# A change to a kernel

A Trainium2 kernel in Tile. Each change is traced through the code before it is run; then its result is given, and at the end why.

## The inputs

From the reference program:

~~~python
D_MODEL = 1024
BATCH = 1
SEQ = 2048
DEPTH = 1
CONV_CH = 512
CONV_WIDTH = 31
N_HEADS = 8
N_KV_HEADS = 2
HEAD_DIM = 64
WINDOW = 128
ATTN_BLOCK = 128
N_GROUPS = 4
EXPERTS_PER_GROUP = 8
N_EXPERTS = N_GROUPS * EXPERTS_PER_GROUP
EXPERT_TOP_K = 2
D_FF_EXPERT = 512
MOE_BLOCK = 128
NORM_EPS = 1e-6
Q_DIM = N_HEADS * HEAD_DIM
KV_DIM = N_KV_HEADS * HEAD_DIM
IN_COLS = 2 * CONV_CH + Q_DIM + 2 * KV_DIM + 2 * D_MODEL
kernel_name = "hybrid_conv_swa_sink_alibi_hiermoe"
_drawn_inputs = setup_inputs
def setup_inputs(seed: int = 0) -> dict:
    key = jax.random.key(seed)
    ks = jax.random.split(key, 24)
    f32 = jnp.float32
    def nrm(k, shape, scale):
        return jax.random.normal(k, shape, f32) * scale
    L = DEPTH
    return {
        "x": jax.random.normal(ks[0], (BATCH, SEQ, D_MODEL), f32),
        "g_mix": 1.0 + nrm(ks[1], (L, D_MODEL), 0.02),
        "w_in": nrm(ks[2], (L, D_MODEL, IN_COLS), D_MODEL ** -0.5),
        "w_dw": nrm(ks[3], (L, CONV_WIDTH, 1, CONV_CH), CONV_WIDTH ** -0.5),
        "b_dw": nrm(ks[4], (L, CONV_CH), 0.02),
        "ln_conv_g": 1.0 + nrm(ks[5], (L, CONV_CH), 0.02),
        "ln_conv_b": nrm(ks[6], (L, CONV_CH), 0.02),
        "sinks": nrm(ks[7], (L, N_HEADS), 0.5),
        "w_conv_out": nrm(ks[8], (L, CONV_CH, D_MODEL), CONV_CH ** -0.5),
        "w_attn_out": nrm(ks[9], (L, Q_DIM, D_MODEL), Q_DIM ** -0.5),
        "w_out": nrm(ks[10], (L, D_MODEL, D_MODEL), D_MODEL ** -0.5),
        "g_ffn": 1.0 + nrm(ks[11], (L, D_MODEL), 0.02),
        "w_group": nrm(ks[12], (L, D_MODEL, N_GROUPS), D_MODEL ** -0.5),
        "b_group": nrm(ks[13], (L, N_GROUPS), 0.01),
        "w_expert": nrm(ks[14], (L, D_MODEL, N_EXPERTS), D_MODEL ** -0.5),
        "b_expert": nrm(ks[15], (L, N_EXPERTS), 0.01),
        "w_gate": nrm(ks[16], (L, N_EXPERTS, D_MODEL, D_FF_EXPERT), D_MODEL ** -0.5),
        "w_up": nrm(ks[17], (L, N_EXPERTS, D_MODEL, D_FF_EXPERT), D_MODEL ** -0.5),
        "w_down": nrm(ks[18], (L, N_EXPERTS, D_FF_EXPERT, D_MODEL), D_FF_EXPERT ** -0.5),
        "g_final": 1.0 + nrm(ks[19], (D_MODEL,), 0.02),
    }
def setup_inputs(seed=0):
    import zlib
    import numpy as np
    out = dict(_drawn_inputs(seed))
    spreads = {}
    factors = {'g_mix': 3.146,
     'ln_conv_g': 10.199,
     'ln_conv_b': 11.262,
     'sinks': 37.742,
     'b_group': 24.378,
     'b_expert': 18.337,
     'g_final': 8.059,
     'b_dw': 6.489,
     'g_ffn': 4.526}
    for name, (base, spread) in spreads.items():
        noise = np.random.default_rng([zlib.crc32(name.encode()), seed]).standard_normal(out[name].shape)
        drawn = base * np.exp(spread * noise) if base else spread * noise
        out[name] = __import__('jax').numpy.asarray(drawn.astype(out[name].dtype))
    for name, factor in factors.items():
        out[name] = (out[name] * factor).astype(out[name].dtype)
    return out
~~~

## The kernel

This version passes the check below. Parts that the changes do not touch are left out, as marked.

~~~python
from contextlib import ExitStack
import concourse.bass as bass
import concourse.tile as tile
from concourse import mybir
from concourse._compat import with_exitstack
from concourse.masks import make_identity
F32 = mybir.dt.float32
F32R = mybir.dt.float32r
BF16 = mybir.dt.bfloat16
I32 = mybir.dt.int32
AF = mybir.ActivationFunctionType
OP = mybir.AluOpType
AX = mybir.AxisListType
ENG = mybir.EngineType
PSUM = bass.MemoryType.PSUM
T, D = 2048, 1024
CC, CW = 512, 31
NH, HD, WIN = 8, 64, 128
NG, EG, NE = 4, 8, 32
FF = 512
# ... lines 21 to 26 stand in the diff
NBMAX = T // 128
KD = D // 128
BIG = 1.0e30
def _f(ap):
    return ap.bitcast(F32)
def rsqrt(nc, pool, x, shape, scale, tag):
    V = nc.vector
    v = pool.tile(shape, F32, name=tag + "v")
    V.tensor_scalar(v, x, scale, EPS, op0=OP.mult, op1=OP.add)
    r = pool.tile(shape, F32, name=tag + "r")
    nc.scalar.activation(r, v, AF.Sqrt)
    V.reciprocal(r, r)
    V.tensor_tensor(v, v, r, OP.mult)
    V.tensor_tensor(v, v, r, OP.mult)
    V.tensor_scalar(v, v, -0.5, 1.5, op0=OP.mult, op1=OP.add)
    V.tensor_tensor(r, r, v, OP.mult)
    return r
class Dense:
    def __init__(self, tc, ctx, con, a, d):
        self.tc, self.nc, self.con, self.a, self.d = tc, tc.nc, con, a, d
        ec = ctx.enter_context
        self.xn = ec(tc.tile_pool(name="xn", bufs=1))
        self.gm = ec(tc.tile_pool(name="gm", bufs=24))
        self.raw = ec(tc.tile_pool(name="draw", bufs=3))
        self.whi = ec(tc.tile_pool(name="dwhi", bufs=3))
        self.wlo = ec(tc.tile_pool(name="dwlo", bufs=3))
        self.wk = ec(tc.tile_pool(name="dwk", bufs=1))
        self.sm = ec(tc.tile_pool(name="dsm", bufs=2))
        self.ps = ec(tc.tile_pool(name="dps", bufs=1, space=PSUM))
        wk = self.wk
        self.hist = wk.tile([128, 4, CW - 1], F32, name="hist")
        self.nc.vector.memset(self.hist, 0.0)
        self.khi, self.klo, self.vhi, self.vlo = [
            wk.tile([128, 128 + TC], F32R, name=n) for n in ("khi", "klo", "vhi", "vlo")]
        self.xhi, self.xlo = [self.xn.tile([128, KD, TC], F32R, name=n) for n in ("xhi", "xlo")]
        self.qhi, self.qlo = [wk.tile([128, 4, TC], F32R, name=n) for n in ("qhi", "qlo")]
    def unit(self, dt=F32):
        return self.gm.tile([128, CW - 1 + TC], dt, name="gm")
    def scratch(self):
        return self.wk.tile([128, TC], F32, name="sg", bufs=3)
    def mm(self):
        return self.ps.tile([128, 512], F32, name="mm", bufs=4)
    def tp(self):
        return self.ps.tile([128, 512], F32, name="tp", bufs=2)
# ... lines 71 to 87 stand in the diff
            (wh, wl), (xh, xl) = ws[k], xs[k]
            for i, (w, x) in enumerate(((wh, xh), (wh, xl), (wl, xh))):
# ... lines 90 to 136 stand in the diff
                next(self.bg[0])
# ... lines 138 to 172 stand in the diff
        self.acc.append(a)
        nc.vector.tensor_scalar(a, v[:, 0:TC], con.cw[:, t, 0:1], con.cw[:, t, CW:CW + 1], op0=OP.mult, op1=OP.add)
        yield
# ... lines 176 to 193 stand in the diff
        nc.scalar.activation(t2, rs, AF.Square)
# ... lines 195 to 317 stand in the diff
            nc.sync.dma_start(self.d.h[rows, :], hs[i])
            sq = self.scratch().bitcast(BF16)
            nc.scalar.activation(sq, hs[i], AF.Square, accum_out=ss[:, i:i + 1])
        rs = self.rstd(ss, NT, D)
        for i in range(NT):
# ... lines 323 to 350 stand in the diff
        def t(name, *s, dt=F32):
            return sm.tile([128, NT] + list(s), dt, name=name, bufs=1)
        def bc(ap, n):
            return ap.unsqueeze(2).to_broadcast([128, NT, n])
        def io(ap, n):
            return ap[:, 0:n].unsqueeze(1).to_broadcast([128, NT, n])
        def argmax(x, n, tag):
            mx = t(tag + "m")
            V.tensor_reduce(mx, x, AX.X, OP.max)
            eq = t(tag + "q", n)
            V.tensor_tensor(eq, x, bc(mx, n), OP.is_equal)
            V.tensor_tensor(eq, eq, io(con.iom, n), OP.mult)
            ix = t(tag + "i")
            V.tensor_reduce(ix, eq, AX.X, OP.min)
# ... lines 365 to 367 left out
        gl = L[:, :, 0:NG]
# ... lines 369 to 371 left out
        nc.scalar.activation(gs, gs, AF.Exp)
        pg = t("pg")
        V.tensor_reduce(pg, gs, AX.X, OP.add)
        V.reciprocal(pg, pg)
        em = t("em", NG, EG)
        el = L[:, :, NG:].rearrange("p i (g e) -> p i g e", e=EG)
        for i in range(NT):
            V.tensor_tensor(em[:, i], el[:, i], goh[:, i, :].unsqueeze(2).to_broadcast([128, NG, EG]), OP.mult)
        ei = t("ei", EG)
        V.tensor_reduce(ei, em.rearrange("p i g e -> p i e g"), AX.X, OP.add)
        m1, i1, o1 = argmax(ei, EG, "a")
        e2 = t("e2", EG)
        V.scalar_tensor_tensor(e2, o1, -BIG, ei, op0=OP.mult, op1=OP.add)
        m2, i2, _ = argmax(e2, EG, "b")
        ex = t("ex")
        V.tensor_tensor(ex, m2, m1, OP.subtract)
        nc.scalar.activation(ex, ex, AF.Exp)
        r = t("r")
        V.tensor_scalar(r, ex, 1.0, None, op0=OP.add)
        V.reciprocal(r, r)
        V.tensor_tensor(r, r, pg, OP.mult)
# ... lines 393 to 395 left out
        V.tensor_tensor(w[:, :, 1, 1], r, ex, OP.mult)
        nc.gpsimd.iota(ent[:, :, :, 0], pattern=[[128, NT], [0, 2]], base=c * TC, channel_multiplier=1)
        eid = t("eid", 2)
        gb = t("gb")
        V.tensor_scalar(gb, gix, float(EG), float(32 * EG + 32), op0=OP.mult, op1=OP.add)
        V.tensor_tensor(eid[:, :, 0], gb, i1, OP.add)
        V.tensor_tensor(eid[:, :, 1], gb, i2, OP.add)
        oh = t("oh", 2, NE)
        for k in range(2):
            V.tensor_tensor(oh[:, :, k, :], con.io32k.unsqueeze(1).to_broadcast([128, NT, NE]), bc(eid[:, :, k], NE),
                            OP.is_equal)
        A = t("A", NE, dt=BF16)
        V.tensor_tensor(A, oh[:, :, 0, :], oh[:, :, 1, :], OP.add)
        pp = self.tp()
        for i in range(NT):
# ... lines 411 to 414 left out
        o = pp[:, NT * NE:(NT + 1) * NE]
        for i in range(NT):
            nc.tensor.matmul(o, con.one, A[:, i, :], start=i == 0, stop=i == NT - 1)
        pos = t("pos", NE)
        V.tensor_tensor(pos, pp[:, 0:NT * NE].rearrange("p (i e) -> p i e", e=NE),
                        con.run.unsqueeze(1).to_broadcast([128, NT, NE]), OP.add)
        V.tensor_tensor(con.run, con.run, o, OP.add)
        for k in range(2):
            V.tensor_tensor(oh[:, :, k, :], oh[:, :, k, :], pos, OP.mult)
        sp = t("sp", 2)
        V.tensor_reduce(sp, oh, AX.X, OP.add)
# ... lines 426 to 429 left out
        V.tensor_copy(sh, si)
        rw = t("rw", 2)
        V.tensor_scalar(rw, eid, float(NBMAX), None, op0=OP.mult)
        V.scalar_tensor_tensor(rw, sp, float(NE * NBMAX), rw, op0=OP.mult, op1=OP.add)
        V.scalar_tensor_tensor(rw, sh, float(1 - 128 * NE * NBMAX), rw, op0=OP.mult, op1=OP.add)
        ri = t("ri", 2, dt=I32)
        V.tensor_copy(ri, rw)
        for i in range(NT):
            for k in range(2):
                st = nc.gpsimd.indirect_dma_start(
                    out=self.d.slots, out_offset=bass.IndirectOffsetOnAxis(ap=ri[:, i, k:k + 1], axis=0),
                    in_=ent[:, i, k, :], in_offset=None)
                for o in self.d.scat:
# ... lines 443 to 470 stand in the diff
        self.order = dict((i, i) for i in range(FIXED))
        ec = ctx.enter_context
        self.raw = ec(tc.tile_pool(name="raw", bufs=RAW, reuse_waits="tile"))
        self.w = ec(tc.tile_pool(name="w", bufs=WBUF, reuse_waits="tile"))
        wk = self.wk = ec(tc.tile_pool(name="mwk", bufs=1, reuse_waits="tile"))
        self.ps = ec(tc.tile_pool(name="mps", bufs=1, space=PSUM))
        self.W, self.sl, self.code = {}, {}, {}
    def setup(self):
        wk = self.wk
        self.h = wk.tile([128, FF], F32, name="h")
        self.pidx = wk.tile([128, 1], I32, name="pidx")
        self.xb = wk.tile([128, D], F32, name="xb")
        self.xe = wk.tile([128, D], F32, name="xe")
        for t in (self.xb, self.xe):
            self.nc.gpsimd.memset(t, 0.0)
    def split(self, hi, lo, src):
        self.nc.scalar.copy(hi, src)
        self.nc.vector.tensor_sub(lo, src, _f(hi))
# ... lines 489 to 491 left out
    def fetch(self, i, cs):
        out = []
        for c in cs if i < NE else ():
            r = self.raw.tile([128, 1024], F32, name="r")
            if c < KD:
                src = self.of((self.a.w_gate, self.a.w_up)[c % 2], i).rearrange("(k p) c -> p k c", p=128)
                self.nc.sync.dma_start(r.rearrange("p (k c) -> p k c", c=FF), src[:, c // 2 * 2:c // 2 * 2 + 2, :])
            else:
                src = self.of(self.a.w_down, i)
                self.nc.sync.dma_start(r, src[(c - KD) * 128:(c - KD + 1) * 128, :])
            w = self.w.tile([128, 2, 1024], F32R, name="w")
            self.W.setdefault(i, {})[c] = (w[:, 0, :], w[:, 1, :])
            out.append((w, r))
        return out
    def halve(self, ws):
        for w, r in ws:
            self.split(w[:, 0, :], w[:, 1, :], r)
    def load(self, i, cs):
        self.halve(self.fetch(i, cs))
    def load_slots(self, i):
        if i >= NE:
            return
        t = self.wk.tile([128, NBMAX, 2], I32, name="sl", bufs=4)
# ... lines 515 to 528 left out
    def px(self, base):
        return self.ps.tile([128, 512], F32, name="pxb" if base else "pxe", bufs=2)
    def pend_h(self, base):
        nc = self.nc
        ph = self.px(base)
        for f in range(4):
            nc.tensor.transpose(ph[:, f * 128:(f + 1) * 128], self.h[:, f * 128:(f + 1) * 128], self.con.ident)
        hi = self.wk.tile([128, 512], F32R, name="hThi")
        lo = self.wk.tile([128, 512], F32R, name="hTlo")
        self.split(hi, lo, ph)
        return hi, lo
    def down(self, W, hT):
        nc = self.nc
        py = [self.ps.tile([128, 512], F32, name=f"py{s}", bufs=1) for s in range(2)]
        for f in range(4):
            fs = slice(f * 128, (f + 1) * 128)
            whi, wlo = W[KD + f]
            for i, (h, w) in enumerate(((hT[0], whi), (hT[0], wlo), (hT[1], whi))):
# ... lines 547 to 557 left out
    def block(self, e, col, xg, pend, rest=(), mid=None, after=None, base=False):
        nc, con = self.nc, self.con
        tag = "b" if base else "e"
        xhi = self.wk.tile([128, D], F32R, name="xh" + tag)
        xlo = self.wk.tile([128, D], F32R, name="xl" + tag)
        def tx(s):
            pt = self.px(base)
# ... lines 565 to 567 left out
            ss = slice(s * 512, (s + 1) * 512)
            self.split(xhi[:, ss], xlo[:, ss], pt)
        pg = self.ps.tile([128, FF], F32, name="pg", bufs=1)
        pu = self.ps.tile([128, FF], F32, name="pu", bufs=1)
        def gate_up(k0, k1):
            W = self.W[e]
            for x, part in ((xhi, 0), (xhi, 1), (xlo, 0)):
                for k in range(k0, k1):
                    st, sp = k == 0 and x is xhi and part == 0, k == KD - 1 and x is xlo
# ... lines 577 to 590 left out
        py = self.down(pend, hT) if pend is not None else None
# ... lines 592 to 600 left out
    def run(self):
        tc, nc = self.tc, self.nc
        self.load_slots(0)
        self.load_slots(1)
        self.gather(self.col(0, 0)[0], self.xb)
        for e in range(NE):
            v = self.code[e]
            more = v > NE + NE - 1
            for case in tc.Switch({ENG.Pool: more}, 2):
                if case == 1:
                    self.gather(self.col(e, 1)[0], self.xe)
            nxt = []
            def early():
                self.load_slots(e + 2)
                if e + 1 < NE:
                    self.gather(self.col(e + 1, 0)[0], self.xb)
            def after():
                nxt.extend(self.fetch(e + 1, range(AHEAD)))
                for case in tc.Switch({ENG.Activation: more, ENG.DVE: more}, 2):
                    if case == 0:
                        self.halve(nxt)
            self.block(e, self.col(e, 0), self.xb, self.W.get(e - 1), range(AHEAD, 12),
                       early, after, True)
            self.W.pop(e - 1, None)
            self.extra(e, 1, v, nxt)
        self.scatter(self.down(self.W[NE - 1], self.pend_h(True)))
    def extra(self, e, b, v, nxt):
        tc = self.tc
        with tc.If(v > b * NE + NE - 1):
            if b < 4:
                def mid():
# ... lines 632 to 641 left out
def expert_order(tc, pool, con, pt):
# ... lines 643 to 646 left out
    V.scalar_tensor_tensor(kr, con.run, big, con.io32k, op0=OP.mult, op1=OP.add)
# ... lines 648 to 655 left out
    last = float(NE - FIXED - 1)
# ... lines 657 to 666 left out
    V.tensor_scalar(nbf, con.run, 127.0, None, op0=OP.add)
# ... lines 668 to 678 left out
class NS:
    pass
def constants(tc, ctx, a):
    nc = tc.nc
    con = NS()
    p = ctx.enter_context(tc.tile_pool(name="con", bufs=1))
    con.pool = p
    con.ident = p.tile([128, 128], F32, name="ident")
    make_identity(nc, con.ident)
    con.eps = p.tile([128, 1], F32, name="eps")
    nc.vector.memset(con.eps, EPS)
    con.io32k = p.tile([128, NE], F32, name="io32k")
    nc.gpsimd.iota(con.io32k, pattern=[[1, NE]], base=0, channel_multiplier=0, allow_small_or_imprecise_dtypes=True)
    con.late = p.tile([128, NE], F32, name="late")
    nc.vector.memset(con.late, 1.0)
    nc.vector.memset(con.late[:, 0:FIXED], -1.0)
    con.pid = p.tile([128, 2], F32, name="pid")
    nc.gpsimd.iota(con.pid[:, 0:1], pattern=[[0, 1]], base=0, channel_multiplier=1, allow_small_or_imprecise_dtypes=True)
    nc.vector.tensor_scalar(con.pid[:, 1:2], con.pid[:, 0:1], float(FIXED), None, op0=OP.is_ge)
    con.run = p.tile([128, NE], F32, name="run")
    nc.vector.memset(con.run, 0.0)
    return con
def dense_constants(tc, ctx, con, a, dn):
    nc = tc.nc
    p = ctx.enter_context(tc.tile_pool(name="dcon", bufs=1))
    con.mean = p.tile([128, 128], F32, name="mean")
    nc.vector.memset(con.mean, 1.0 / CC)
    con.one = p.tile([128, 128], BF16, name="one")
    nc.vector.memset(con.one, 1.0)
    con.tri = p.tile([128, 128], BF16, name="tri")
    nc.gpsimd.affine_select(con.tri, con.one, [[1, 128]], OP.is_gt, 0.0, base=0, channel_multiplier=-1)
    con.bias = p.tile([128, NH, 2 * WIN], BF16, name="bias")
    con.iom = p.tile([128, EG], F32, name="iom")
    nc.gpsimd.iota(con.iom, pattern=[[1, EG]], base=-32, channel_multiplier=0, allow_small_or_imprecise_dtypes=True)
    con.sel = p.tile([128, 36], F32, name="sel")
    nc.vector.tensor_copy(con.sel, con.ident[:, 0:36])
    nc.vector.tensor_add(con.sel, con.sel, con.ident[:, 36:72])
    con.gffn = p.tile([128, D], F32, name="gffn")
    nc.scalar.dma_start(con.gffn, a.g_ffn.to_broadcast([128, D]))
    con.sinks = p.tile([128, NH], F32, name="sinks")
    nc.scalar.dma_start(con.sinks, a.sinks.to_broadcast([128, NH]))
    con.br = p.tile([128, 36], F32, name="br")
    nc.scalar.dma_start(con.br[:, 0:NG], a.b_group.to_broadcast([128, NG]))
    nc.scalar.dma_start(con.br[:, NG:], a.b_expert.to_broadcast([128, NE]))
    con.cw = p.tile([128, 4, CW + 3], F32, name="cw")
    con.gmix = p.tile([128, D], F32, name="gmix")
    nc.scalar.dma_start(con.gmix, a.g_mix.to_broadcast([128, D]))
    con.wr = p.tile([128, KD, 128], F32R, name="wr")
    rel = dn.scratch()[:, 0:2 * WIN]
# ... lines 728 to 730 left out
    for h in range(NH):
        nc.vector.tensor_scalar(con.bias[:, h, :], rel, -2.0 ** (-8.0 * (h + 1) / NH), None, op0=OP.mult)
    rows = dn.scratch()[0:CW + 3, :]
    nc.scalar.dma_start(rows[0:CW, :], a.w_dw)
    nc.scalar.dma_start(rows[CW:CW + 1, :], a.b_dw)
    nc.scalar.dma_start(rows[CW + 1:CW + 2, :], a.ln_conv_g)
    nc.scalar.dma_start(rows[CW + 2:CW + 3, :], a.ln_conv_b)
    for t in range(4):
        pc = dn.tp()[:, 0:CW + 3]
        nc.tensor.transpose(pc, rows[:, t * 128:(t + 1) * 128], con.ident[0:CW + 3, 0:CW + 3])
        nc.vector.tensor_copy(con.cw[:, t, :], pc)
    wr = dn.scratch()[:, 0:KD * 36].rearrange("p (k c) -> p k c", c=36)
    nc.scalar.dma_start(wr[:, :, 0:NG], a.w_group.rearrange("(k p) c -> p k c", p=128))
    nc.scalar.dma_start(wr[:, :, NG:], a.w_expert.rearrange("(k p) c -> p k c", p=128))
    z = dn.scratch()[:, 0:KD * 56].rearrange("p (k c) -> p k c", c=56)
    nc.vector.memset(z, 0.0)
    nc.vector.tensor_copy(con.wr[:, :, 72:128], z)
    nc.vector.tensor_copy(con.wr[:, :, 0:36], wr)
    nc.vector.tensor_sub(con.wr[:, :, 36:72], wr, _f(con.wr[:, :, 0:36]))
@with_exitstack
def block_kernel(ctx, tc, x, g_mix, w_in, w_dw, b_dw, ln_conv_g, ln_conv_b, sinks, w_conv_out, w_attn_out, w_out,
                 g_ffn, w_group, b_group, w_expert, b_expert, w_gate, w_up, w_down, g_final, out, dbg=None):
    nc = tc.nc
    a = NS()
    a.x, a.g_mix, a.w_in, a.w_dw = x[0], g_mix, w_in[0], w_dw.rearrange("o w i c -> (o w i) c")
    a.b_dw, a.ln_conv_g, a.ln_conv_b, a.sinks = b_dw, ln_conv_g, ln_conv_b, sinks
    a.w_conv_out, a.w_attn_out, a.w_out = w_conv_out[0], w_attn_out[0], w_out[0]
    a.g_ffn, a.w_group, a.b_group, a.w_expert, a.b_expert = g_ffn, w_group[0], b_group, w_expert[0], b_expert
    a.w_gate, a.w_up, a.w_down = w_gate[0], w_up[0], w_down[0]
    d = NS()
    d.h = nc.dram_tensor("h_scratch", [T + 128, D], F32, kind="Internal").ap()
    d.xn2 = nc.dram_tensor("xn2_scratch", [T, D], F32, kind="Internal").ap()
    d.slots = nc.dram_tensor("slot_scratch", [128 * NE * NBMAX, 2], I32, kind="Internal").ap()
    d.scat = []
    con = constants(tc, ctx, a)
    sv = d.slots.rearrange("(p c) w -> p c w", p=128)
    with tc.tile_pool(name="init", bufs=1) as ip:
        e = ip.tile([128, NE * NBMAX, 2], I32, name="empty")
        nc.vector.memset(e, 0)
        nc.gpsimd.iota(e[:, :, 0], pattern=[[0, NE * NBMAX]], base=T, channel_multiplier=1)
        nc.scalar.dma_start(sv, e)
        z = ip.tile([128, D], F32, name="zero")
        nc.vector.memset(z, 0.0)
        nc.scalar.dma_start(d.h[T:T + 128, :], z)
# ... lines 775 to 781 stand in the diff
        m.load(0, range(AHEAD))
        m.setup()
        m.row = expert_order(tc, mo, con, m.ps.tile([128, 512], F32, name="pxe", bufs=2))
        with tc.manual_schedule(engines={ENG.PE, ENG.Activation, ENG.DVE, ENG.Pool}):
            m.run()
    fp = ctx.enter_context(tc.tile_pool(name="fin", bufs=4))
    fc = ctx.enter_context(tc.tile_pool(name="finc", bufs=1))
    gf = fc.tile([128, D], F32, name="gf")
    nc.scalar.dma_start(gf, g_final.unsqueeze(0).to_broadcast([128, D]))
    for i in range(T // 128):
        rows = slice(i * 128, (i + 1) * 128)
        t = fp.tile([128, D], F32, name="ft")
        nc.sync.dma_start(t, d.h[rows, :])
        sq = fp.tile([128, D], F32, name="fsq", bufs=2)
        ss = fp.tile([128, 1], F32, name="fss")
        nc.scalar.activation(sq, t, AF.Square, accum_out=ss)
        rs = rsqrt(nc, fp, ss, [128, 1], 1.0 / D, "f")
        nc.vector.scalar_tensor_tensor(t, t, rs, gf, op0=OP.mult, op1=OP.mult)
        nc.sync.dma_start(out[0, rows, :], t)
_INS = ['x', 'g_mix', 'w_in', 'w_dw', 'b_dw', 'ln_conv_g', 'ln_conv_b', 'sinks', 'w_conv_out', 'w_attn_out', 'w_out',
        'g_ffn', 'w_group', 'b_group', 'w_expert', 'b_expert', 'w_gate', 'w_up', 'w_down', 'g_final']
_OUTS = [((1, 2048, 1024), 'float32')]
def kernel(**inputs):
# ... lines 805 to 807 left out
    from concourse import mybir as _mybir
    from concourse.bass_utils import run_bass_kernel_spmd as _run
    nc = _bacc.Bacc("TRN2", target_bir_lowering=False, num_devices=1)
    arrays, args = {}, []
    for name in _INS:
        arr = _np.ascontiguousarray(inputs[name])
        arrays[f"in_{name}_dram"] = arr
        args.append(nc.dram_tensor(f"in_{name}_dram", arr.shape, _mybir.dt.from_np(arr.dtype), kind="ExternalInput").ap())
    for i, (shape, dtype) in enumerate(_OUTS):
        dt = _mybir.dt.from_np(_np.dtype(dtype))
        args.append(nc.dram_tensor(f"out_{i}_dram", shape, dt, kind="ExternalOutput").ap())
# ... lines 819 to 822 left out
~~~

## The check

Each version is built for the chip and then run in the instruction-level simulator with its race detector on. The run must end, and the outputs must be finite and agree with the reference within bounds. A version can fail by a data race, a semaphore race, a deadlock, NaN or inf, wrong values, a read of memory that it has not written, or a refusal by the build. The simulator fills memory that was never written with NaN and refuses most reads of bytes that still belong to an earlier tile. Tile gives a tile its slot at its first write; tiles of one tag take their slots in the order in which the code first writes them, while other ready work may be reordered; a deadlock over slots is found when the kernel is built. The race detector takes semaphore waits and drains, with what follows from them, as order. Queue order serves between TensorE's matmuls and transposes, except in the row-tile case below; on another engine it does not order a compute instruction's write after an earlier compute instruction's read, whatever the distance. It also counts as data races, when nothing orders them, two engines on one PSUM bank and 32-partition quadrant, reads included; two matmuls from different row tiles of one tiling mode into one bank and quadrant; and two Pool instructions in which different Q7 cores both read or both write the same 16 partitions, the cores being counted from each operand's start partition. A wait on an engine's compute instruction covers its earlier compute instructions. Most reads of SBUF or PSUM bytes last written under another tensor's name are refused, padding included.

## Change 1, to the kernel above

~~~diff
--- before.py
+++ after.py
@@ -21,6 +21,8 @@
 EPS = 1e-6
 TC = 512
 NCH = T // TC
+FILL_A, FILL_B, FILL_C, FILL_F = 3, 3, 3, 5
+NORM_AT = 4
 NT = TC // 128
 RAW, WBUF, AHEAD = 8, 17, 4
 FIXED = 2
@@ -71,17 +73,57 @@
     def split(self, hi, lo, src):
         self.nc.scalar.copy(hi, src)
         self.nc.vector.tensor_sub(lo, src, _f(hi))
-    def weights(self, parts):
-        raw = self.raw.tile([128, 1024], F32, name="raw")
-        for dst, src in parts:
-            self.nc.sync.dma_start(dst(raw), src)
-        hi = self.whi.tile([128, 1024], F32R, name="whi")
-        lo = self.wlo.tile([128, 1024], F32R, name="wlo")
-        self.split(hi, lo, raw)
-        return hi, lo
-    def wcols(self, w, c0):
-        src = w.rearrange("(k p) c -> p k c", p=128)[:, :, c0:c0 + 128]
-        return self.weights([(lambda r: r.rearrange("p (k c) -> p k c", c=128), src)])
+    def plan(self):
+        win = self.a.w_in.rearrange("(k p) c -> p k c", p=128)
+        def cols(w, c0, n, s0=0):
+            return (lambda r: r.rearrange("p (k c) -> p k c", c=128)[:, :, s0:s0 + n],
+                    w[:, :, c0:c0 + n])
+        def wide(w, cs, p0=0, p1=128):
+            return (lambda r: r.rearrange("p (k c) -> p k c", c=256)[p0:p1], w[:, :, cs])
+        conv = [[[cols(win, c0 + t * 128, 128)] for c0 in (CC, 0)] for t in range(4)]
+        q0 = 2 * CC
+        mid = [[cols(win, q0 + 512, 128)], [cols(win, q0 + 640, 128)]]
+        for j in range(4):
+            mid.append([cols(win, q0 + (j + 4 * s) * HD, HD, s0=s * HD) for s in range(2)])
+        for j in range(KD):
+            for s in range(2):
+                mid.append([cols(win, q0 + 768 + s * D + j * 128, 128)])
+        wao = self.a.w_attn_out.rearrange("(s j p) c -> s p j c", s=2, p=HD)
+        wco = self.a.w_conv_out.rearrange("(k p) c -> p k c", p=128)
+        for j in range(0, KD, 2):
+            cs = slice(j * 128, (j + 2) * 128)
+            mid.append([wide(wao[s], cs, 64 * s, 64 * s + 64) for s in range(2)])
+        for j in range(0, KD, 2):
+            mid.append([wide(wco, slice(j * 128, (j + 2) * 128))])
+        wo = self.a.w_out.rearrange("(k p) c -> p k c", p=128)
+        out = [[[wide(wo[:, 4 * s:4 * s + 4, :], slice(q * 256, (q + 1) * 256))] for s in range(2)] for q in range(4)]
+        for t in range(4):
+            yield from conv[t]
+        for c in range(NCH):
+            yield from mid
+            for q in range(4):
+                if c + 1 < NCH:
+                    yield from conv[q]
+                yield from out[q]
+    def fetch(self):
+        parts = next(self.wplan, None)
+        if parts:
+            raw = self.raw.tile([128, 1024], F32, name="raw")
+            for dst, src in parts:
+                self.nc.sync.dma_start(dst(raw), src)
+            self.wraw.append(raw)
+    def halve(self):
+        if self.wraw:
+            raw = self.wraw.pop(0)
+            hi = self.whi.tile([128, 1024], F32R, name="whi")
+            lo = self.wlo.tile([128, 1024], F32R, name="wlo")
+            self.split(hi, lo, raw)
+            self.wready.append((hi, lo))
+    def weights(self):
+        w = self.wready.pop(0)
+        self.fetch()
+        self.halve()
+        return w
     def prod3(self, out, ws, xs):
         n = len(ws)
         for k in range(n):
@@ -90,47 +132,45 @@
                 self.nc.tensor.matmul(out, w, x, start=k == 0 and i == 0, stop=k == n - 1 and i == 2)
     def rstd(self, ss, n, cnt):
         return rsqrt(self.nc, self.sm, ss, [128, n], 1.0 / cnt, "rs")
-    def norm_in(self, c):
+    def norm_x(self, c, i):
         nc, con = self.nc, self.con
-        for i in range(NT):
-            x = self.wk.tile([128, D], F32, name="x", bufs=2)
-            nc.sync.dma_start(x, self.a.x[c * TC + i * 128:c * TC + (i + 1) * 128, :])
-            sq = self.scratch().bitcast(BF16)
-            ss = self.sm.tile([128, 1], F32, name="ss")
-            nc.scalar.activation(sq, x, AF.Square, accum_out=ss)
-            rs = self.rstd(ss, 1, D)
-            nc.vector.scalar_tensor_tensor(x, x, rs, con.gmix, op0=OP.mult, op1=OP.mult)
-            for s in range(2):
-                p = self.tp()
-                for k in range(4):
-                    nc.tensor.transpose(p[:, k * 128:(k + 1) * 128], x[:, (4 * s + k) * 128:(4 * s + k + 1) * 128],
-                                        con.ident)
-                dst = (slice(None), slice(4 * s, 4 * s + 4), slice(i * 128, (i + 1) * 128))
-                self.split(self.xhi[dst], self.xlo[dst], p.rearrange("p (k t) -> p k t", t=128))
-        self.xT = [(self.xhi[:, k, :], self.xlo[:, k, :]) for k in range(KD)]
-    def proj(self, c0=None, w=None):
-        if w is None:
-            w = self.wcols(self.a.w_in, c0)
-        hi, lo = w
+        x = self.wk.tile([128, D], F32, name="x", bufs=2)
+        nc.sync.dma_start(x, self.a.x[c * TC + i * 128:c * TC + (i + 1) * 128, :])
+        sq = self.scratch().bitcast(BF16)
+        ss = self.sm.tile([128, 1], F32, name="ss")
+        nc.scalar.activation(sq, x, AF.Square, accum_out=ss)
+        rs = self.rstd(ss, 1, D)
+        nc.vector.scalar_tensor_tensor(x, x, rs, con.gmix, op0=OP.mult, op1=OP.mult)
+        return x
+    def norm_t(self, i, x):
+        for s in range(2):
+            p = self.tp()
+            for k in range(4):
+                self.nc.tensor.transpose(p[:, k * 128:(k + 1) * 128], x[:, (4 * s + k) * 128:(4 * s + k + 1) * 128],
+                                         self.con.ident)
+            dst = (slice(None), slice(4 * s, 4 * s + 4), slice(i * 128, (i + 1) * 128))
+            self.split(self.xhi[dst], self.xlo[dst], p.rearrange("p (k t) -> p k t", t=128))
+    def proj(self):
+        hi, lo = self.weights()
         p = self.mm()
-        self.prod3(p, [(hi[:, k * 128:(k + 1) * 128], lo[:, k * 128:(k + 1) * 128]) for k in range(KD)], self.xT)
+        self.prod3(p, [(hi[:, k * 128:(k + 1) * 128], lo[:, k * 128:(k + 1) * 128]) for k in range(KD)],
+                   [(self.xhi[:, k, :], self.xlo[:, k, :]) for k in range(KD)])
         return p
-    def conv_in(self, c, t):
+    def conv_in(self, t, fill):
         nc = self.nc
-        pg = self.proj(CC + t * 128)
+        pg = self.proj()
         sg = self.scratch()
         nc.scalar.activation(sg, pg, AF.Sigmoid)
-        self.behind(self.CONV_STEP)
-        pa = self.proj(t * 128)
+        self.behind(fill)
+        pa = self.proj()
         v = self.unit()
         nc.gpsimd.tensor_copy(v[:, 0:CW - 1], self.hist[:, t, :])
+        self.behind(fill)
         nc.vector.tensor_mul(v[:, CW - 1:], pa, sg)
         nc.gpsimd.tensor_copy(self.hist[:, t, :], v[:, TC:])
-        self.behind(self.CONV_STEP)
         if t == 0:
             self.acc = []
         self.bg.append(self.conv(t, v))
-    CONV_STEP = 5
     def behind(self, n):
         while n and self.bg:
             try:
@@ -138,35 +178,38 @@
                 n -= 1
             except StopIteration:
                 self.bg.pop(0)
+    def put(self, *steps):
+        self.side.extend(steps)
+    def step(self, n=1):
+        for _ in range(n):
+            if self.side:
+                self.side.pop(0)()
     def qkv(self, c):
         nc, con = self.nc, self.con
-        win = self.a.w_in.rearrange("(k p) c -> p k c", p=128)
-        q0 = 2 * CC
         if c:
             for t in (self.khi, self.klo, self.vhi, self.vlo):
                 nc.scalar.copy(t[:, 0:128], _f(t[:, TC:]))
-        p = self.proj(q0 + 512)
+        p = self.proj()
+        self.step()
+        self.behind(FILL_B)
         self.split(self.khi[:, 128:], self.klo[:, 128:], p)
-        self.behind(self.CONV_STEP)
-        p = self.proj(q0 + 640)
+        p = self.proj()
+        self.step()
+        self.behind(FILL_B)
         vc = self.scratch()
         nc.scalar.copy(vc, p)
-        pv = self.tp()
-        for i in range(NT):
-            nc.tensor.transpose(pv[:, i * 128:(i + 1) * 128], vc[:, i * 128:(i + 1) * 128], con.ident)
-        self.split(self.vhi[:, 128:], self.vlo[:, 128:], pv)
-        self.behind(self.CONV_STEP)
         for j in range(4):
-            parts = []
-            for s in range(2):
-                cs = q0 + (j + 4 * s) * HD
-                parts.append((lambda r, s=s: r.rearrange("p (k c) -> p k c", c=128)[:, :, s * HD:(s + 1) * HD],
-                              win[:, :, cs:cs + HD]))
-            p = self.proj(w=self.weights(parts))
+            p = self.proj()
+            if j == 0:
+                pv = self.tp()
+                for i in range(NT):
+                    nc.tensor.transpose(pv[:, i * 128:(i + 1) * 128], vc[:, i * 128:(i + 1) * 128], con.ident)
+                self.split(self.vhi[:, 128:], self.vlo[:, 128:], pv)
+            self.step()
+            self.behind(FILL_B)
             nc.scalar.activation(self.qhi[:, j, :], p, AF.Copy, scale=HD ** -0.5)
             nc.vector.scalar_tensor_tensor(self.qlo[:, j, :], p, HD ** -0.5, _f(self.qhi[:, j, :]),
                                            op0=OP.mult, op1=OP.subtract)
-            self.behind(self.CONV_STEP)
     def conv(self, t, v):
         nc, con = self.nc, self.con
         a = self.unit()[:, :TC]
@@ -176,18 +219,19 @@
         for j in range(1, CW):
             nc.vector.scalar_tensor_tensor(a, v[:, j:j + TC], con.cw[:, t, j:j + 1], a, op0=OP.mult, op1=OP.add)
             yield
-    def conv_norm(self, c):
+    def conv_norm(self):
         nc, con = self.nc, self.con
         pm = self.mm()
         for t in range(4):
             nc.tensor.matmul(pm, con.mean, self.acc[t], start=t == 0, stop=t == 3)
+        yield
+        pv = self.mm()
         for t in range(4):
             nc.vector.tensor_sub(self.acc[t], self.acc[t], pm)
-        pv = self.mm()
-        for t in range(4):
             sq = self.scratch()
             nc.scalar.activation(sq, self.acc[t], AF.Square)
             nc.tensor.matmul(pv, con.mean, sq, start=t == 0, stop=t == 3)
+        yield
         rs, t2 = self.scratch(), self.scratch()
         nc.scalar.activation(rs, pv, AF.Sqrt, bias=con.eps)
         nc.vector.reciprocal(rs, rs)
@@ -195,123 +239,179 @@
         nc.vector.scalar_tensor_tensor(t2, pv, EPS, t2, op0=OP.add, op1=OP.mult)
         nc.vector.tensor_scalar(t2, t2, -0.5, 1.5, op0=OP.mult, op1=OP.add)
         nc.vector.tensor_mul(rs, rs, t2)
+        yield
         self.y = []
         for t in range(4):
-            a = self.acc[t]
-            nc.vector.tensor_mul(a, a, rs)
-            nc.scalar.activation(a, a, AF.Silu, bias=con.cw[:, t, CW + 2:CW + 3], scale=con.cw[:, t, CW + 1:CW + 2])
+            nc.vector.tensor_mul(self.acc[t], self.acc[t], rs)
+        for t in range(4):
+            nc.scalar.activation(self.acc[t], self.acc[t], AF.Silu, bias=con.cw[:, t, CW + 2:CW + 3],
+                                 scale=con.cw[:, t, CW + 1:CW + 2])
+        yield
+        for t in range(4):
             hi, lo = self.unit(F32R)[:, :TC], self.unit(F32R)[:, :TC]
-            self.split(hi, lo, a)
+            self.split(hi, lo, self.acc[t])
             self.y.append((hi, lo))
-    def gate(self, j):
-        g = []
-        for s in range(2):
-            p = self.proj(2 * CC + 768 + s * D + j * 128)
-            t = self.unit()[:, :TC]
-            self.nc.scalar.activation(t, p, AF.Sigmoid)
-            g.append(t)
-            self.behind(self.CONV_STEP)
-        self.gates.append(g)
-    def attend(self, c, n, kv):
-        nc, con, wk, sm = self.nc, self.con, self.wk, self.sm
-        first = c == 0 and n == 0
-        k0 = 128 if first else 0
-        ps_ = slice(64 * kv, 64 * kv + 64)
-        qs = slice(n * 128, n * 128 + 128)
-        ks = slice(n * 128 + k0, n * 128 + 256)
-        S = wk.tile([128, 4, 256], F32, name="h", bufs=NT)
-        sink = con.sinks[:, kv * 4:kv * 4 + 4]
-        m = sm.tile([128, 4], F32, name="m")
+            if t == 1:
+                yield
+    def gate(self):
+        p = self.proj()
+        t = self.unit()[:, :TC]
+        self.gates.append(t)
+        return t, p
+    def at(self, c, i):
+        s = NS()
+        s.n, s.kv = i // 2, i % 2
+        s.k0 = 128 if c == 0 and s.n == 0 else 0
+        s.ps = slice(64 * s.kv, 64 * s.kv + 64)
+        s.qs = slice(s.n * 128, s.n * 128 + 128)
+        return s
+    def scores(self, s):
+        s.S = self.wk.tile([128, 4, 256], F32, name="h", bufs=NT)
+        ks = slice(s.n * 128 + s.k0, s.n * 128 + 256)
+        s.sc = []
         for pair in range(2):
             p = self.ps.tile([128, 2, 256], F32, name="sc", bufs=2)
+            s.sc.append(p)
             for hh in range(2):
                 j = pair * 2 + hh
                 ops = ((self.qhi, self.khi), (self.qhi, self.klo), (self.qlo, self.khi))
                 for i, (q, k) in enumerate(ops):
-                    nc.tensor.matmul(p[:, hh, k0:], q[ps_, j, qs], k[ps_, ks], start=i == 0, stop=i == 2)
-            for hh in range(2):
-                j = pair * 2 + hh
-                nc.vector.tensor_tensor_reduce(S[:, j, k0:], p[:, hh, k0:], con.bias[:, kv * 4 + j, k0:], 1.0,
-                                               sink[:, j:j + 1], OP.add, OP.max, m[:, j:j + 1])
+                    self.nc.tensor.matmul(p[:, hh, s.k0:], q[s.ps, j, s.qs], k[s.ps, ks], start=i == 0, stop=i == 2)
+    def softmax(self, s):
+        nc, con, sm = self.nc, self.con, self.sm
+        S, k0, kv = s.S, s.k0, s.kv
+        sink = con.sinks[:, kv * 4:kv * 4 + 4]
+        m = sm.tile([128, 4], F32, name="m")
+        for j in range(4):
+            nc.vector.tensor_tensor_reduce(S[:, j, k0:], s.sc[j // 2][:, j % 2, k0:], con.bias[:, kv * 4 + j, k0:],
+                                           1.0, sink[:, j:j + 1], OP.add, OP.max, m[:, j:j + 1])
         nm = sm.tile([128, 4], F32, name="nm")
         nc.vector.tensor_scalar(nm, m, -1.0, None, op0=OP.mult)
+        es = sm.tile([128, 4], F32, name="es")
+        nc.vector.tensor_tensor(es, sink, nm, OP.add)
         den = sm.tile([128, 4], F32, name="den")
+        nc.scalar.activation(es, es, AF.Exp)
         for j in range(4):
             nc.scalar.activation(S[:, j, k0:], S[:, j, k0:], AF.Exp, bias=nm[:, j:j + 1], accum_out=den[:, j:j + 1])
-        es = sm.tile([128, 4], F32, name="es")
-        nc.vector.tensor_tensor(es, sink, nm, OP.add)
-        nc.scalar.activation(es, es, AF.Exp)
-        nc.vector.tensor_tensor(den, den, es, OP.add)
-        rd = sm.tile([128, 4], F32, name="rd")
-        nc.vector.reciprocal(rd, den)
+        s.den, s.es = den, es
+    def scaled(self, s):
+        nc = self.nc
+        nc.vector.tensor_tensor(s.den, s.den, s.es, OP.add)
+        rd = self.sm.tile([128, 4], F32, name="rd")
+        nc.vector.reciprocal(rd, s.den)
         for j in range(4):
-            nc.vector.tensor_scalar(S[:, j, k0:], S[:, j, k0:], rd[:, j:j + 1], None, op0=OP.mult)
-        PT = {}
-        for kb in range(1 if first else 0, 2):
+            nc.vector.tensor_scalar(s.S[:, j, s.k0:], s.S[:, j, s.k0:], rd[:, j:j + 1], None, op0=OP.mult)
+    def probs_t(self, s):
+        s.kbs = range(1 if s.k0 else 0, 2)
+        s.P = []
+        for kb in s.kbs:
             p = self.tp()
             for j in range(4):
-                nc.tensor.transpose(p[:, j * 128:(j + 1) * 128], S[:, j, kb * 128:(kb + 1) * 128], con.ident)
-            hi = wk.tile([128, 512], F32R, name="phi", bufs=2)
-            lo = wk.tile([128, 512], F32R, name="plo", bufs=2)
+                self.nc.tensor.transpose(p[:, j * 128:(j + 1) * 128], s.S[:, j, kb * 128:(kb + 1) * 128],
+                                         self.con.ident)
+            hi = self.wk.tile([128, 512], F32R, name="phi", bufs=2)
+            lo = self.wk.tile([128, 512], F32R, name="plo", bufs=2)
             self.split(hi, lo, p)
-            PT[kb] = (hi, lo)
-        o = self.mm()
-        kbs = sorted(PT)
-        self.prod3(o, [(self.vhi[:, (n + kb) * 128:(n + kb + 1) * 128], self.vlo[:, (n + kb) * 128:(n + kb + 1) * 128])
-                       for kb in kbs], [PT[kb] for kb in kbs])
-        src = o[ps_, :].rearrange("p (j q) -> p j q", q=128)
-        self.split(self.qhi[ps_, :, qs], self.qlo[ps_, :, qs], src)
+            s.P.append((hi, lo))
+    def values(self, s):
+        s.o = self.mm()
+        self.prod3(s.o, [tuple(v[:, (s.n + kb) * 128:(s.n + kb + 1) * 128] for v in (self.vhi, self.vlo))
+                         for kb in s.kbs], s.P)
+    def heads(self, s):
+        src = s.o[s.ps, :].rearrange("p (j q) -> p j q", q=128)
+        self.split(self.qhi[s.ps, :, s.qs], self.qlo[s.ps, :, s.qs], src)
+    def mix(self, c):
+        nc = self.nc
+        self.gates = []
+        cur, last = self.at(c, 0), None
+        self.scores(cur)
+        self.softmax(cur)
+        self.scaled(cur)
+        norm = self.conv_norm()
+        for i in range(8):
+            nxt = self.at(c, i + 1) if i < 7 else None
+            if nxt:
+                self.scores(nxt)
+            ta, pa = self.gate()
+            if last:
+                self.heads(last)
+            if nxt:
+                self.softmax(nxt)
+            nc.scalar.activation(ta, pa, AF.Sigmoid)
+            self.step()
+            if i >= NORM_AT:
+                next(norm, None)
+            self.behind(FILL_C)
+            if nxt:
+                self.scaled(nxt)
+            self.probs_t(cur)
+            tb, pb = self.gate()
+            nc.scalar.activation(tb, pb, AF.Sigmoid)
+            self.step()
+            self.behind(FILL_C)
+            if i == NORM_AT - 1:
+                self.behind(1000)
+            if i >= NORM_AT:
+                next(norm, None)
+            self.values(cur)
+            cur, last = nxt, cur
+        for _ in norm:
+            pass
+        self.heads(last)
     def merge_attn(self, c):
         nc = self.nc
-        wao = self.a.w_attn_out.rearrange("(s j p) c -> s p j c", s=2, p=HD)
         for j in range(0, KD, 2):
-            cs = slice(j * 128, (j + 2) * 128)
-            r3 = lambda r: r.rearrange("p (k c) -> p k c", c=256)
-            hi, lo = self.weights([(lambda r: r3(r)[0:64], wao[0, :, :, cs]), (lambda r: r3(r)[64:128], wao[1, :, :, cs])])
+            hi, lo = self.weights()
+            if c + 1 < NCH:
+                x = self.norm_x(c + 1, j // 2)
             for s in range(2):
                 p = self.mm()
                 self.prod3(p, self.wtiles(hi, lo, s), [(self.qhi[:, k, :], self.qlo[:, k, :]) for k in range(4)])
-                ga = self.gates[j + s][1]
+                ga = self.gates[2 * (j + s) + 1]
                 nc.vector.tensor_mul(ga, ga, p)
+            if c + 1 < NCH:
+                self.norm_t(j // 2, x)
     @staticmethod
     def wtiles(hi, lo, s):
         return [(hi[:, k * 256 + s * 128:k * 256 + (s + 1) * 128], lo[:, k * 256 + s * 128:k * 256 + (s + 1) * 128])
                 for k in range(4)]
     def merge_conv(self, c):
         nc = self.nc
-        wco = self.a.w_conv_out.rearrange("(k p) c -> p k c", p=128)
         self.mg = []
         for j in range(0, KD, 2):
-            cs = slice(j * 128, (j + 2) * 128)
-            hi, lo = self.weights([(lambda r: r.rearrange("p (k c) -> p k c", c=256), wco[:, :, cs])])
+            hi, lo = self.weights()
             for s in range(2):
                 p = self.mm()
                 self.prod3(p, self.wtiles(hi, lo, s), self.y)
-                gc, ga = self.gates[j + s]
+                gc, ga = self.gates[2 * (j + s):2 * (j + s) + 2]
                 nc.vector.tensor_mul(p, gc, p)
                 nc.vector.tensor_add(p, ga, p)
                 mh, ml = self.unit(F32R)[:, :TC], self.unit(F32R)[:, :TC]
                 self.split(mh, ml, p)
                 self.mg.append((mh, ml))
-    def out_proj(self, c):
-        nc, con, wk = self.nc, self.con, self.wk
-        hs = []
+    def out_proj(self, c, q):
+        nc = self.nc
+        if q == 0:
+            self.hs = []
+            for i in range(NT):
+                h = self.wk.tile([128, D], F32, name="h", bufs=NT)
+                nc.sync.dma_start(h, self.a.x[c * TC + i * 128:c * TC + (i + 1) * 128, :])
+                self.hs.append(h)
+        cs = slice(q * 256, (q + 1) * 256)
+        ws = []
+        for s in range(2):
+            hi, lo = self.weights()
+            ws += [(hi[:, k * 256:(k + 1) * 256], lo[:, k * 256:(k + 1) * 256]) for k in range(4)]
         for i in range(NT):
-            h = wk.tile([128, D], F32, name="h", bufs=NT)
-            nc.sync.dma_start(h, self.a.x[c * TC + i * 128:c * TC + (i + 1) * 128, :])
-            hs.append(h)
-        wo = self.a.w_out.rearrange("(k p) c -> p k c", p=128)
-        for q in range(4):
-            cs = slice(q * 256, (q + 1) * 256)
-            ws = []
-            for s in range(2):
-                hi, lo = self.weights([(lambda r: r.rearrange("p (k c) -> p k c", c=256), wo[:, 4 * s:4 * s + 4, cs])])
-                ws += [(hi[:, k * 256:(k + 1) * 256], lo[:, k * 256:(k + 1) * 256]) for k in range(4)]
-            for i in range(NT):
-                p = self.mm()
-                ts = slice(i * 128, (i + 1) * 128)
-                self.prod3(p[:, :256], [(mh[:, ts], ml[:, ts]) for mh, ml in self.mg], ws)
-                nc.vector.tensor_add(hs[i][:, cs], hs[i][:, cs], p[:, :256])
+            p = self.mm()
+            ts = slice(i * 128, (i + 1) * 128)
+            self.prod3(p[:, :256], [(mh[:, ts], ml[:, ts]) for mh, ml in self.mg], ws)
+            if i % 2:
+                self.behind(FILL_F)
+            nc.vector.tensor_add(self.hs[i][:, cs], self.hs[i][:, cs], p[:, :256])
+    def norm_h(self, c):
+        nc, con = self.nc, self.con
+        hs = self.hs
         ss = self.sm.tile([128, NT], F32, name="ss")
         for i in range(NT):
             rows = slice(c * TC + i * 128, c * TC + (i + 1) * 128)
@@ -323,28 +423,41 @@
             rows = slice(c * TC + i * 128, c * TC + (i + 1) * 128)
             nc.vector.scalar_tensor_tensor(hs[i], hs[i], rs[:, i:i + 1], con.gffn, op0=OP.mult, op1=OP.mult)
             nc.sync.dma_start(self.d.xn2[rows, :], hs[i])
-        self.hs = hs
     def router(self, c):
         nc, con, wk, sm = self.nc, self.con, self.wk, self.sm
-        pl = self.mm()
-        for k in range(KD):
+        st = NS()
+        hs = self.hs
+        def turn(k):
             p = self.tp()
             for i in range(NT):
-                nc.tensor.transpose(p[:, i * 128:(i + 1) * 128], self.hs[i][:, k * 128:(k + 1) * 128], con.ident)
+                nc.tensor.transpose(p[:, i * 128:(i + 1) * 128], hs[i][:, k * 128:(k + 1) * 128], con.ident)
             hi = wk.tile([128, 512], F32R, name="phi", bufs=2)
             lo = wk.tile([128, 512], F32R, name="plo", bufs=2)
             self.split(hi, lo, p)
-            nc.tensor.matmul(pl, con.wr[:, k, :], hi, start=k == 0, stop=False)
-            nc.tensor.matmul(pl, con.wr[:, k, :], lo, start=False, stop=k == KD - 1)
-        lt = self.scratch()
-        nc.scalar.copy(lt, pl)
-        pt = self.tp()
-        for i in range(NT):
-            nc.tensor.matmul(pt[:, i * 36:(i + 1) * 36], lt[:, i * 128:(i + 1) * 128], con.sel, start=True, stop=True)
-        L = sm.tile([128, NT, 36], F32, name="L", bufs=1)
-        ptv = pt[:, 0:NT * 36].rearrange("p (i e) -> p i e", e=36)
-        nc.vector.tensor_tensor(L, ptv, con.br.unsqueeze(1).to_broadcast([128, NT, 36]), OP.add)
-        self.route(c, L)
+            return hi, lo
+        def logits(k, x):
+            if k == 0:
+                st.pl = self.mm()
+            nc.tensor.matmul(st.pl, con.wr[:, k, :], x[0], start=k == 0, stop=False)
+            nc.tensor.matmul(st.pl, con.wr[:, k, :], x[1], start=False, stop=k == KD - 1)
+        def pair(k):
+            if k:
+                logits(k - 2, st.x[0])
+                logits(k - 1, st.x[1])
+            if k < KD:
+                st.x = turn(k), turn(k + 1)
+        def last():
+            lt = self.scratch()
+            nc.scalar.copy(lt, st.pl)
+            pt = self.tp()
+            for i in range(NT):
+                nc.tensor.matmul(pt[:, i * 36:(i + 1) * 36], lt[:, i * 128:(i + 1) * 128], con.sel, start=True,
+                                 stop=True)
+            L = sm.tile([128, NT, 36], F32, name="L", bufs=1)
+            ptv = pt[:, 0:NT * 36].rearrange("p (i e) -> p i e", e=36)
+            nc.vector.tensor_tensor(L, ptv, con.br.unsqueeze(1).to_broadcast([128, NT, 36]), OP.add)
+            self.route(c, L)
+        return [lambda: self.norm_h(c)] + [lambda k=k: pair(k) for k in range(0, KD + 1, 2)] + [last]
     def route(self, c, L):
         nc, con, sm = self.nc, self.con, self.sm
         V = nc.vector
@@ -443,28 +556,31 @@
                     self.tc.declare_no_dep(st.ins, o.ins, reason="rows of another assignment")
                 self.d.scat.append(st)
     def run(self):
-        self.bg = []
-        self.norm_in(0)
+        self.bg, self.side = [], []
+        self.wplan, self.wraw, self.wready = self.plan(), [], []
+        x = [self.norm_x(0, 0)]
+        for _ in range(3):
+            self.fetch()
+        for i in range(NT):
+            if i + 1 < NT:
+                x.append(self.norm_x(0, i + 1))
+            self.norm_t(i, x[i])
+            if i >= 2:
+                self.halve()
+        self.fetch()
+        for t in range(4):
+            self.conv_in(t, FILL_A)
         for c in range(NCH):
-            self.gates = []
-            for t in range(0 if c == 0 else 2, 4):
-                self.conv_in(c, t)
             self.qkv(c)
-            for i in range(8):
-                self.gate(i)
-                if i == 6:
-                    self.behind(1000)
-                    self.conv_norm(c)
-                self.attend(c, i // 2, i % 2)
+            self.mix(c)
             self.merge_attn(c)
             self.merge_conv(c)
-            if c + 1 < NCH:
-                self.norm_in(c + 1)
-            self.out_proj(c)
-            if c + 1 < NCH:
-                for t in range(2):
-                    self.conv_in(c + 1, t)
-            self.router(c)
+            for q in range(4):
+                if c + 1 < NCH:
+                    self.conv_in(q, FILL_F)
+                self.out_proj(c, q)
+            self.side = self.router(c)
+        self.step(1000)
 class Moe:
     def __init__(self, tc, ctx, con, a, d):
         self.tc, self.nc, self.con, self.a, self.d = tc, tc.nc, con, a, d
@@ -775,7 +891,8 @@
     with ExitStack() as dctx:
         dn = Dense(tc, dctx, con, a, d)
         dense_constants(tc, dctx, con, a, dn)
-        dn.run()
+        with tc.manual_schedule(engines={ENG.PE, ENG.Activation, ENG.DVE}):
+            dn.run()
     with ExitStack() as mctx:
         mo = mctx.enter_context(tc.tile_pool(name="ord", bufs=1))
         m = Moe(tc, mctx, con, a, d)
~~~

### Trace

1. Hunks in order.
 - Constants: `FILL_A, FILL_B, FILL_C, FILL_F`, `NORM_AT = 4`.
 - `plan`/`fetch`/`halve`/`weights`: weights become a prefetch stream over tags `raw`, `whi`, `wlo` (3 slots each).
 - `norm_in` splits into `norm_x` (tag `x`, 2 slots; `ss`, `sg`) and `norm_t` (tag `tp`; `xhi`/`xlo`).
 - `proj`, `conv_in`, `qkv`: consume the stream, with `step` and `behind` interleaved.
 - `conv_norm` becomes a generator (`mm`, `sg`, `gm`).
 - `attend` splits into `scores`, `softmax`, `scaled`, `probs_t`, `values`, `heads`, driven by `mix`; gates become a flat list.
 - `merge_attn` also normalises the next chunk; `out_proj` takes one quarter; `norm_h` is separate; `router` returns seven deferred steps.
 - `run` is reordered, and `dn.run()` goes under `manual_schedule` for PE, Activation and DVE.

2. Does the plan yield weights in the order they are popped? `conv_in` pops the gate, then the value; `conv` uses `for c0 in (CC, 0)`. `mid` gives k (q0+512), v (q0+640), four q pairs with `s0=s * HD`, sixteen gates, four `wao`, four `wco`. The consumers are `qkv` (6 pops), `mix` (8 × 2), `merge_attn` (4) and `merge_conv` (4). Then per q the plan gives `conv[q]` (only if `c + 1 < NCH`) and two of `out[q]`, matching `conv_in(q, FILL_F)` followed by `out_proj(c, q)`. Each entry's parts together cover 8×128 or 4×256 columns, so the whole raw tile is written; the two `wao` halves fill partitions 0-63 and 64-127. At the end `next(self.wplan, None)` and `if self.wraw` stop cleanly.

3. Raw slots. Three fetches, halves at i=2 and i=3, then a fourth fetch: two raws pending, two pairs ready. Each `weights` fetches into the slot of a raw already halved earlier in the code. Three slots suffice.

4. Could `whi`/`wlo` deadlock? A single `weights` leaves popped + 2 ready = 3. In `out_proj` two pops precede any matmul: the first leaves w1, w2, w3; the second halves w4, which needs w1's slot. w1 is last read in the i=3 `prod3`, later in code.
 - The ACT copy of w4 therefore waits for PE through i=3; DVE's w4 subtraction waits for ACT, and every `tensor_add(self.hs[i]...)` stands behind it.
 - PE must then run i=0..3 without any of those adds. It needs four `mm` banks, and the tag has `bufs=4`. Are all four free? The `conv_in` products were read by Sigmoid and `tensor_mul(v...)`, both before w4; the `merge_attn` products by earlier `tensor_mul(ga, ga, p)`, the `merge_conv` products by earlier splits; the previous quarter's four by earlier adds. The router's `pl` has ended (step 6).
 - PE's other inputs, w1, w2 and `mg`, are written earlier. PE finishes four products, w1 is released, ACT and DVE go on. It is tight, but there is no cycle in the per-engine orders.

5. `gm`, 24 slots.
 - At `out_proj`: 16 `mg` + 4 `v` + 4 `a` = 24 at most.
 - `mix` i=3: 8 gates + at most 8, and `behind(1000)` finishes the at most 124 conv steps.
 - The norm generator is advanced twice per i from 4: mean and variance at i=4, scale and Silu at i=5, splits at i=6. First split pair: 13 gates + 4 acc + 4 y = 21 as an upper count. Second, at t=3: 14 + 8 + 1 = 23. At i=7: 16 + 8 = 24.
 - First `merge_conv`: 24 held, but `tensor_mul(p, gc, p)` and `tensor_add(p, ga, p)` end one pair before `mh`, `ml` are written. It fits, with no need on a later reader.

6. `mm` elsewhere. The router steps are `norm_h`, `pair(0)`…`pair(8)`, `last`: seven. `qkv` runs six and `mix` i=0 the seventh. `pl` lives from `pair(2)` at j=0 until `lt` is copied. Meanwhile each q projection or gate holds one bank, so two are busy; slots come from a free pool, so a long-lived bank blocks nobody. In the norm stages `pv`, `o` and `pa` make three.

7. `tp`, `phi`, `plo`, `sc`. `pair(k)` emits the logits of the old pair before turning two new ones, so two `phi` and two `plo` slots suffice; `pair(8)` ends them before `probs_t` at i=0. `probs_t` makes at most two and `values` reads them before the next trip. `softmax(nxt)` empties both `sc` banks before the next `scores`. `pv` in `qkv` is split before its `step`.

8. Tag `h`, four slots. `hs` is last read by `pair(6)`, the fifth step, inside `qkv`; the first `S` write is `softmax(cur)` in the following `mix`. `router` captures `hs = self.hs`, and `norm_h` runs before `out_proj` replaces the list. Two `S` tiles at a time otherwise.

9. Small tags. `den` and `es` live from `softmax` to `scaled` only, with two slots. `sg` has three: `rs` crosses one yield at i=5, where `side` is empty; `vc` crosses one projection; `conv_in` holds one across `behind`. In `run` the third `x` needs x[0], whose transposes in `norm_t(0, ...)` are already emitted.

10. Are values overwritten early? `norm_t` in `merge_attn` replaces `xhi`/`xlo` after the last gate projection of the chunk. `heads(last)` writes the q region of a head group and block already scored; `scores(nxt)` reads another. `self.acc = []` at the next `conv_in(0)` follows the chunk's y splits. `hist` is copied out before it is rewritten, per t. The flat gate index `2 * (j + s)` agrees with `ta`, `tb` order, and `merge_attn` uses the odd one.

11. Never-written reads: for c=0, n=0, `k0 = 128` limits scores and softmax, and `kbs` is `range(1, 2)`, so neither the unset first key block nor the unset `S` columns are read. All later blocks have their copies from `t[:, TC:]`.

12. Races. Tile still emits the semaphores under a fixed order. PSUM users get separate banks: 4 `mm` + 2 `tp` + 2 `sc` = 8. The Trainium skill says `first_mm` clears `has_written` over the bank and written quadrants; the only long-open group, `pl`, keeps a bank to itself, and the two score groups of one bank run one after the other. No operand moved to an engine that cannot take it, and Pool touches SBUF only. Several lines of `route` are left out; the printed parts keep code order and single-use names.

13. Forecast: no fault found. The riskiest access is the fourth `whi` tile in `out_proj`, written before w1 is consumed; `name="mm", bufs=4` closes it because PE can complete all four products without DVE. Remaining doubt lies in how the builder schedules that tight spot.

Verdict before the run: it passes the check (chance of passing: 77 in 100).

### Result

The version passed the check.

## Why change 1 passed

A near version deadlocked:

~~~text
DeadlockException: Deadlock detected!
Tile x_2136 (needed by I-2137, InstDMACopy from kernel.py::138) is waiting for a slot of tag 'x' (without tag= or offset=, a tile's tag is its name) of pool 'dwk' (bufs=2); all of that tag's slots are held by x_2010, x_2073.
Tile gm_1992 (needed by I-1994, InstTensorTensor from kernel.py::75) is waiting for a slot of tag 'gm' (without tag= or offset=, a tile's tag is its name) of pool 'gm' (bufs=24); all of that tag's slots are held by gm_1045, gm_1114, gm_1169, gm_1247, gm_1305, gm_1383, gm_1441, gm_1520, gm_1552, gm_1637, gm_1717, gm_1790, gm_1874, gm_1923, gm_1927, gm_1928, gm_1931, gm_1932, gm_1985, gm_1987, gm_1988, gm_1991, gm_923, gm_990.
[cut]
~~~

From that version to this one:

~~~diff
--- before.py
+++ after.py
@@ -23,5 +23,5 @@
 NCH = T // TC
 FILL_A, FILL_B, FILL_C, FILL_F = 3, 3, 3, 5
-NORM_AT = 5
+NORM_AT = 4
 NT = TC // 128
 RAW, WBUF, AHEAD = 8, 17, 4
~~~

Tag `gm` has `bufs=24`, and it holds the gates, the conv results and the split `y` tiles. The write that decides between the two versions is `lo` for t=3 in `conv_norm`: `self.acc[3]` is the source of that very split, so its slot cannot be freed first.

With `NORM_AT = 4`, two `next(norm, None)` per trip put the last two splits in the second half of i=6, after 14 gates: 14 + 6 earlier `y` tiles + `acc[3]` + the new `hi` and `lo` = 23 slots. The last two gates come after that: 16 + 8 = 24.

With `NORM_AT = 5` the same splits fall in i=7, after all 16 gates: 16 + 6 + 1 + 2 = 25. The message agrees: gm_1992, needed by an InstTensorTensor, finds 24 holders, among them gm_1991, likely its own `hi`. No gate can leave before `merge_attn` and `merge_conv`, which come later in the fixed order. The wait of x_2136 on x_2010 and x_2073 is likely a consequence, since the next chunk's `norm_x` stands behind the stuck split. The rule that a tile waits for its tag's slot comes from the message, and that the build finds the cycle comes from the check's description; the counts come from the code.

On a chip. No chip run of this version is shown, and a pass in the simulator leaves that open.

The trace in hindsight. The forecast was right. Step 5 decided it: "14 + 8 + 1 = 23" and "16 + 8 = 24" recount exactly against 24 slots. No step's conclusion is false, though the last sentence of step 11 is loose: `if c:` makes the copies from `t[:, TC:]` only from the second chunk on, and only its n=0 block reads them; the other blocks read columns split in their own chunk. Step 13 ranked the fourth `whi` tile as riskiest, but the near version broke in `gm`, which step 5 had already closed with one slot to spare at the last split. Step 4's count of four products against `bufs=4` holds, and the pass settles step 13's open doubt about that tight spot when building. Step 12 rested partly on left-out lines of `route`; the pass settles those for this check only.

To carry over. When a generator's stages are interleaved with a loop that keeps allocating from the same tag, count the live tiles at its last allocation, including the source still being read, for the exact trip at which that stage runs.
